# A change to a kernel

A Trainium2 kernel in raw Bass. Each change is traced through the code before it is run; then its result is given, and at the end why.

## The inputs

From the reference program:

~~~python
D_MODEL = 1024
BATCH = 1
SEQ = 256
DEPTH = 1
N_HEADS = 8
QK_NOPE_DIM = 64
QK_ROPE_DIM = 32
V_HEAD_DIM = 64
Q_LORA_RANK = 256
KV_LORA_RANK = 128
ATTN_WIDTH = N_HEADS * V_HEAD_DIM
CONV_WIDTH = 512
CONV_K = 3
N_BRANCH = 2
BRANCH_WIDTH = 512
D_FF = 2816
N_SUB = 3
ROPE_THETA = 10000.0
Q_BLOCK = 128
EPS = 1e-6
IN_COLS = Q_LORA_RANK + KV_LORA_RANK + QK_ROPE_DIM + 3 * CONV_WIDTH + N_BRANCH * D_MODEL
GRID_W = 64
HEAD_DIM_A = 128
N_Q_HEADS_A = 8
N_KV_HEADS_A = 2
HEAD_DIM_B = 64
N_HEADS_PER_DIL = 4
DIL_PAIRS = ((128, 1), (512, 4), (2048, 16))
N_HEADS_B = N_HEADS_PER_DIL * len(DIL_PAIRS)
BAND_BLOCK = 64
N_REL_BUCKETS = 32
REL_MAX_DIST = 1024
D_FF_2 = 4 * D_MODEL
D_PLE = 256
NORM_EPS = 1e-6
NEG_INF = -1e30
SPLIT_SIZES = (
    N_Q_HEADS_A * HEAD_DIM_A,
    N_KV_HEADS_A * HEAD_DIM_A,
    N_KV_HEADS_A * HEAD_DIM_A,
    N_HEADS_B * HEAD_DIM_B,
    N_HEADS_B * HEAD_DIM_B,
    N_HEADS_B * HEAD_DIM_B,
    D_MODEL,
    D_MODEL,
)
def setup_inputs(seed=0):
    out = dict(first_inputs(seed))
    for name, value in second_inputs(seed + 1).items():
        if name != "x":
            out[name + "_2"] = value
    return out
def setup_inputs(seed=0):
    import zlib
    import numpy as np
    out = dict(_drawn_inputs(seed))
    spreads = {}
    factors = {'b_ada': 2.871,
     'q_a_norm': 8.0,
     'kv_a_norm': 8.0,
     'q_norm_nope': 8.0,
     'k_norm_nope': 8.0,
     'q_norm_rope': 8.0,
     'k_norm_rope': 8.0,
     'norm_mix_g_2': 7.644,
     'b_gate_2': 21.684,
     'q_norm_g_2': 8.0,
     'k_norm_g_2': 8.0,
     'norm_ple_g_2': 200.0,
     'norm_mlp_g_2': 5.835,
     'p_2': 3.428,
     'w_ple_gate_2': 4.888,
     'w_ple_2': 3.437}
    for name, (base, spread) in spreads.items():
        noise = np.random.default_rng([zlib.crc32(name.encode()), seed]).standard_normal(out[name].shape)
        drawn = base * np.exp(spread * noise) if base else spread * noise
        out[name] = __import__('jax').numpy.asarray(drawn.astype(out[name].dtype))
    for name, factor in factors.items():
        out[name] = (out[name] * factor).astype(out[name].dtype)
    return out
~~~

## The kernel

This version passes the check below. Parts that the changes do not touch are left out, as marked.

~~~python
from contextlib import ExitStack
import concourse.bass as bass
from concourse import mybir
F32 = mybir.dt.float32
F32R = mybir.dt.float32r
I32 = mybir.dt.int32
ALU = mybir.AluOpType
ACT = mybir.ActivationFunctionType
AX = mybir.AxisListType
P = 128
S = 256
T = S // P
D = 1024
KD = D // P
N = 512
EPS = 1e-6
UNIT = 4 * N
SLOTS = 3
D_FF = 2816
FG = 256
GROUPS = D_FF // FG
D_FF_2 = 4096
GROUPS_2 = D_FF_2 // N
H = 8
NOPE, ROPE = 64, 32
QK = NOPE + ROPE
Q_LORA, KV_LORA = 256, 128
C0 = Q_LORA + KV_LORA + ROPE
MLA_SCALE = float(QK) ** -0.5
CH = 512
HA, HKV, DA = 8, 2, 128
HB, DB, NG = 4, 64, 3
# ... lines 33 to 42 left out
ADA = 3 * 3 * KD
PAIRS = KD
ADA_FIRST = 2 * KD
ADA_RING3 = 6 * KD
RING4, RING = 4, 3
FIRST = 4
# ... lines 49 to 53 left out
U_BRC, U_BRA, U_WO = 51, 53, 55
# ... lines 55 to 80 left out
def build(nc, A, out):
    ctx = ExitStack()
    with ctx:
        def sb(name, shape, dt=F32):
            return ctx.enter_context(nc.sbuf_tensor(name, shape, dt))
        signals = {}
        def sig(name):
            if name not in signals:
                signals[name] = ctx.enter_context(nc.semaphore(name))
            return signals[name]
# ... lines 91 to 97 left out
        ident = sb("ident", [P, P])
        ones = sb("ones", [P, P])
        cols = sb("cols", [P, NCOLS])
        rows = sb("rows", [P, NROWS])
        mod = sb("mod", [P, ADA])
# ... lines 103 to 109 left out
        nm = sb("nm", [P, 16])
        den = sb("den", [P, 16])
# ... lines 112 to 118 left out
            def take(self, n):
                a = arena[:, self.at:self.at + n]
                self.at += n
                assert self.at <= 19968
                return a
        def shaped(ap, pattern, **kw):
            return ap.rearrange(pattern, **kw)
        sp = Space()
        xn = shaped(sp.take(T * D), "p (t d) -> p t d", t=T)
        hy = shaped(sp.take(KD * S), "p (k s) -> p k s", k=KD)
# ... lines 129 to 135 stand in the diff
        gain_row = sp.take(D)
        psig = shaped(sp.take(T * D), "p (t d) -> p t d", t=T)
        trig_at = 19968 - 2 * 2 * T * ROPE
        tables = shaped(arena[:, trig_at:19968], "p (w u t r) -> p w u t r", w=2, u=2, t=T)
        YP = ctx.enter_context(nc.psum_tensor("YP", [P, 4 * N], F32))
        GP = ctx.enter_context(nc.psum_tensor("GP", [P, 2 * N], F32))
        TP = ctx.enter_context(nc.psum_tensor("TP", [P, 2 * N], F32))
        def bank(ps, n):
            return ps[:, n * N:(n + 1) * N]
        def pair(ps, n=0):
# ... lines 146 to 178 left out
        w_hi, w_lo, w_used = sig("unit_hi"), sig("unit_lo"), sig("unit_used")
        dma_ada = [sig(f"ada_loaded{i}") for i in range(RING4)]
        pair_loaded = [sig(f"ada_pair_loaded{i}") for i in range(4)]
        ada_done = sig("ada_done")
        def col(name, k=0, n=1):
            a = COLS[name][0] + k
            return cols[:, a:a + n]
# ... lines 186 to 191 stand in the diff
        def two(n0, k):
# ... lines 193 to 195 left out
        hidT = two(0, 4)
        cT = two(0, 3)
        oT, ocT = two(0, 4), two(2048, 4)
        obT, mT2 = two(0, 2), two(0, 8)
        pT = two(2048, 2)
        mT = (hT_hi, hT_lo)
        oaT = (hT_hi, hT_lo)
        sp = Space()
# ... lines 204 to 230 left out
        sp = Space()
# ... lines 232 to 253 left out
        sp = Space(12288)
# ... lines 255 to 260 left out
        turn = shaped(sp.take(2 * T * 16), "p (u t r) -> p u t r", u=2, t=T)
        junk = shaped(arena[:, 2048:4096], "p (t d) -> p t d", t=T)
        xT = shaped(arena[:, 2048:4096], "p (k s) -> p k s", k=KD)
# ... lines 264 to 317 left out
        def _(pool):
# ... lines 319 to 345 left out
            pool.wait_ge(ada_done, ADA)
# ... lines 347 to 360 left out
        def _(pe):
            def passes(out_ap, xT, k, t, slot, at, width, start, stop):
                tok = slice(t * P, (t + 1) * P)
                hi, lo = whi[:, slot, at:at + width], wlo[:, slot, at:at + width]
                nc.tensor.matmul(out_ap, xT[0][:, k, tok], hi, start=start, stop=False)
                nc.tensor.matmul(out_ap, xT[0][:, k, tok], lo, start=False, stop=False)
                return nc.tensor.matmul(out_ap, xT[1][:, k, tok], hi, start=False, stop=stop)
            def project(u, xT, nk, outs, width=N, each=None):
                for k in range(nk):
                    if k % 4 == 0:
                        pe.wait_ge(w_lo, u + k // 4 + 1)
                    if each is not None:
                        pe.wait_ge(sig(each[0]), each[1] + k + 1)
                    for t in range(T):
                        last = passes(outs[t][:, 0:width], xT, k, t, (u + k // 4) % SLOTS, (k % 4) * N, width,
# ... lines 376 to 389 stand in the diff
                        if phase < 3:
# ... lines 391 to 399 left out
            def project_by_unit(phase, u, outs):
                for half in range(2):
                    pe.wait_ge(w_lo, u + half + 1)
# ... lines 403 to 411 left out
            def project_first(phase, u, outs, insert, width=N):
                for t in range(T):
                    for k in range(KD):
                        if (t, k) == insert:
                            turn_tile(phase, 1)
                        if t == 0 and k % 4 == 0:
                            pe.wait_ge(w_lo, u + k // 4 + 1)
                        pe.wait_ge(sig(f"h{t}"), ready(phase, t, k))
                        last = passes(outs[t][:, 0:width], (hT_hi, hT_lo), k, t, (u + k // 4) % SLOTS, k % 4 * N, width,
# ... lines 421 to 434 stand in the diff
                    if (t, n) == by_tile[-1] and phase is not None:
# ... lines 436 to 442 stand in the diff
                    if (t, n) != by_tile[-1]:
                        last.then_inc(sig("y_part"), 1)
            def project_tiles(u, xT, nk, outs, phase=None, at=None):
                for t in range(T):
                    for k in range(nk):
                        if t == 0 and k % 4 == 0:
                            pe.wait_ge(w_lo, u + k // 4 + 1)
# ... lines 450 to 461 left out
            def swiglu(f, u0):
                hid_ready, hidT_ready, turned_h = sig("hid"), sig("hidT"), sig("hid_turned")
                past = GROUPS * f
                def up(v, slot, half):
                    pe.wait_ge(w_lo, v + 1)
# ... lines 467 to 471 left out
                def turn(i):
                    pe.wait_ge(hid_ready, i + (past + 1))
                    for k in range(2):
                        for t in range(T):
# ... lines 476 to 488 stand in the diff
                    if k:
                        pe.wait_ge(w_lo, k + 1)
                    pe.wait_ge(sig("h0"), k + 1)
                    for i, g in enumerate(PIECES if k == 0 else range(FIRST)):
                        if k == 0 and i < FIRST - 1:
                            pe.wait_ge(sig("first_wlo"), i + 1)
                        elif k == 0:
                            pe.wait_ge(w_lo, 1)
                        if k == 0 and g == 1:
                            pe.wait_ge(sig("xT"), KD // 2)
# ... lines 499 to 516 left out
                if f == 0:
# ... lines 518 to 523 left out
                    first_rows(1)
# ... lines 525 to 532 stand in the diff
                    turn(0)
                    up(u0 + 3, (u0 + 3) % SLOTS, 1)
# ... lines 535 to 546 stand in the diff
                                  halves(GP), halves(TP))
            x_hl = (hT_hi, hT_lo)
            pe.wait_ge(sig("c_loaded"), 16)
            pe.wait_ge(sig("ones_set"), 1)
# ... lines 551 to 558 left out
            for k in range(KD):
                for t in range(T):
                    last = nc.tensor.transpose(x_bank(0, k)[:, t * P:(t + 1) * P], xn[:, t, k * P:(k + 1) * P],
                                               ident[:, :])
                if k % 2:
                    last.then_inc(sig("turned0"), 1)
            for _ in range(WARM):
                nc.tensor.transpose(TP[:, 0:P], ident[:, :], ident[:, :])
# ... lines 567 to 573 stand in the diff
            pe.wait_ge(sig("x_part1"), summed(1, 0))
# ... lines 575 to 591 left out
            pe.wait_ge(w_lo, U_UQ + 1)
# ... lines 593 to 630 left out
            def some_chunks(a, b, waits):
                for m in range(a, b):
# ... lines 633 to 635 left out
                    if m < 16:
                        u, k, nk, xT = U_GATE + 4 + 2 * (m // 8), m % 8, KD, x_hl
                    else:
                        u, k, nk, xT = U_BRC + (m - 16) // 4, m % 4, 4, ocT
# ... lines 640 to 658 left out
            def scores(h):
# ... lines 660 to 662 left out
                ps = bank(GP, h % 2)
# ... lines 664 to 712 left out
            pe.wait_ge(sig("qkT_copied"), H)
            for h in range(H):
# ... lines 715 to 717 left out
            some_chunks(23, 24, fill_waits)
# ... lines 719 to 725 stand in the diff
                    for t in range(T):
                        last = nc.tensor.transpose(YP[:, k * S + t * P:k * S + (t + 1) * P],
# ... lines 728 to 742 stand in the diff
                    last = passes(bank(GP, t), x_hl, k, t, (U_WO + k // 4) % SLOTS, k % 4 * N, N, k == 0, k == KD - 1)
                if k % 4 == 3:
                    last.then_inc(w_used, 1)
            project_tiles(U_WO + 2, x_hl, KD, T01, 2, 7)
# ... lines 747 to 760 left out
            def class_chunk(u, k):
                if k % 4 == 0:
                    pe.wait_ge(w_lo, u + k // 4 + 1)
# ... lines 764 to 767 left out
            def chunk_of(u, k):
                if k % 4 == 0:
                    pe.wait_ge(w_lo, u + k // 4 + 1)
# ... lines 771 to 1009 left out
        def _(act):
# ... lines 1011 to 1016 left out
            def his(a, b):
                for v in range(a, b):
                    hi(v // SLOTS, v % SLOTS)
            def square(phase, t, n):
                act.wait_ge(sig(f"x_part{t}"), summed(phase, n))
                nc.scalar.activation(xn[:, t, part(n)], x[:, t, part(n)], ACT.Square, scale=1.0 / 32,
                                     accum_out=xs[:, 2 * n, t:t + 1]).then_inc(sig(f"squares{t}"), 1)
# ... lines 1024 to 1031 left out
            def shifted(phase, t, ks):
                act.wait_ge(sig("mod_ready"), phase)
                for k in ks:
                    act.wait_ge(sig(f"turned{t}"), turned(phase, t, k))
                    nc.scalar.activation(hy[:, k, tok(t)], x_bank(phase, k)[:, tok(t)], ACT.Identity,
                                         bias=mod[:, 24 * phase + k:24 * phase + k + 1], scale=modA[:, k:k + 1])\
# ... lines 1038 to 1042 left out
            def gained(phase, t, gain, ks=range(KD)):
                for k in ks:
                    act.wait_ge(sig(f"turned{t}"), turned(phase, t, k))
                    nc.scalar.activation(hT_hi[:, k, tok(t)], x_bank(phase, k)[:, tok(t)], ACT.Identity,
                                         scale=col(gain, k)).then_inc(sig(f"h_hi{t}"), 1)
            def scaled_hi(name, ready, base, ps, dst, n, gain, first=0):
                for k in range(first, n):
                    act.wait_ge(sig(ready), base + k // 2 + 1)
# ... lines 1051 to 1060 stand in the diff
                act.wait_ge(sig("bvec"), g + 1)
                n = min(SPAN, RUNS * RUN - g * SPAN)
                copy(bvec[0:HB, g * SPAN:g * SPAN + n], ps[0:HB, 0:n], "bvec_set")
            def first_gain(k):
                act.wait_ge(ada_done, 2 * k + 1)
# ... lines 1066 to 1068 left out
            def first_h(k):
                act.wait_ge(sig("modA"), k + 1)
                act.wait_ge(ada_done, 2 * k + 2)
                nc.scalar.activation(hy0[:, k, :], xT[:, k, :], ACT.Identity, bias=mod[:, k:k + 1],
                                     scale=modA[:, k:k + 1]).then_inc(sig("hy_ready0"), 1)
                act.wait_ge(sig("hy_ready0"), k + 1)
                nc.scalar.activation(hT_hi[:, k, :], hy0[:, k, :], ACT.Copy).then_inc(sig("h_hi0"), 1)
            def swiglu(f, u0):
                def silu_of(i, v):
                    act.wait_ge(w_used, v + 1)
                    if not isinstance(i, int) or i >= 1:
# ... lines 1080 to 1088 stand in the diff
                def first_silu_of(i):
                    if i < FIRST - 1:
# ... lines 1091 to 1096 left out
                def first_hi(i):
                    act.wait_ge(sig("hid_turned"), i + 1)
                    nc.scalar.activation(first_hidT(i)[0], first_turn(i).rearrange("p (k s) -> p k s", k=2),
                                         ACT.Copy).then_inc(sig("hidT_hi"), 1)
# ... lines 1101 to 1115 left out
                else:
                    his(u0 + 3, u0 + 4)
# ... lines 1118 to 1138 stand in the diff
            act.dma_start(cols[:, :], A["cols"]).then_inc(sig("consts"), 16)
            act.wait_ge(sig("c_spread"), 1)
            nc.scalar.activation(c_act[:, :], GP[:, :], ACT.Silu).then_inc(sig("c_act"), 1)
            act.wait_ge(sig("x_loaded0"), 16)
            nc.scalar.activation(junk[:, 0, :], x[:, 0, :], ACT.Square, accum_out=xs[:, 0, 0:1])\
# ... lines 1144 to 1150 left out
            def first_hi_piece(i):
                c = slice(PIECES[i] * N, (PIECES[i] + 1) * N)
                nc.scalar.activation(whi[:, 0, c], raw[:, 0, c], ACT.Copy)\
                    .then_inc(sig("first_whi") if i < FIRST - 1 else w_hi, 1)
# ... lines 1155 to 1161 left out
            act.wait_ge(sig("xT"), 1)
# ... lines 1163 to 1168 left out
            act.wait_ge(sig("xT"), KD // 2)
# ... lines 1170 to 1188 left out
            act.dma_start(bias_row[:, :], bvec[0:HB, :]).then_inc(sig("bias_row_stored"), 16)
            act.dma_start(causal[:, :], A["causal"]).then_inc(sig("table_loaded"), 16)
            his(36, 38)
            for t in range(T):
# ... lines 1193 to 1198 stand in the diff
            for k in range(3):
                nc.scalar.activation(cT[0][:, k, :], TP[:, k * S:(k + 1) * S], ACT.Identity,
                                     scale=col("q_a", k) if k < 2 else col("kv_a"))\
# ... lines 1202 to 1205 left out
            for t in range(T):
# ... lines 1207 to 1212 left out
                nc.scalar.activation(Kn[:, t, :, 0:NOPE], bank(GP, t).rearrange("p (h d) -> p h d", h=H),
                                     ACT.Copy).then_inc(sig("k_in"), 1)
            nc.scalar.activation(Qn[:, :, :, NOPE:QK], TP[:, 0:2 * 256].rearrange("p (t h d) -> p t h d", t=T, h=H),
                                 ACT.Copy).then_inc(sig("q_in"), 1)
# ... lines 1217 to 1238 left out
            nc.scalar.activation(gates[:, :, N:2 * N], pair(GP), ACT.Sigmoid).then_inc(sig("gate_set"), 1)
# ... lines 1240 to 1253 left out
            for r in range(2, H):
                heads_copy(r)
            act.wait_ge(w_used, U_GATE + 6)
# ... lines 1257 to 1274 stand in the diff
                act.wait_ge(sig("p_turned"), h + 1)
# ... lines 1276 to 1281 stand in the diff
            nc.scalar.activation(oT[0][:, 0:2, :], bank(TP, 0).rearrange("p (k s) -> p k s", k=2), ACT.Copy)\
                .then_inc(sig("oT_hi"), 1)
# ... lines 1284 to 1289 stand in the diff
            his(55, 56)
            his(56, 57)
            def merged_hi(a, b):
                for k in range(a, b):
# ... lines 1294 to 1301 stand in the diff
            his(58, 60)
# ... lines 1303 to 1318 left out
            act.dma_start(gates2[:, 0, :], A["b_gate"].partition_broadcast(P)).then_inc(sig("b_gate"), 16)
            act.dma_start(gates2[:, 1, :], A["b_gate"].partition_broadcast(P)).then_inc(sig("b_gate"), 16)
# ... lines 1321 to 1361 left out
            def exps_a(h):
                act.wait_ge(sig("ma_ready"), h + 1)
                if h >= 2:
                    act.wait_ge(sig("pa_turned"), h - 1)
                for t in range(T):
                    c = 2 * (h % 4) + t
                    last = nc.scalar.activation(pa[:, h % 2, t * S:(t + 1) * S],
                                                GP[:, (h % 2) * N + t * S:(h % 2) * N + (t + 1) * S], ACT.Exp,
                                                bias=nm[:, c:c + 1], scale=rs[:, t * HA + h:t * HA + h + 1],
                                                accum_out=den[:, c:c + 1])
                last.then_inc(sig("pa_ready"), 1)
            def exps_b(s):
                act.wait_ge(sig("mb_ready"), s + 1)
                c = 8 + s % 4
                nc.scalar.activation(pa[:, s % 2, 0:SEEN], pa[:, s % 2, 0:SEEN], ACT.Exp, bias=nm[:, c:c + 1],
                                     accum_out=den[:, c:c + 1]).then_inc(sig("pb_ready"), 1)
            exps_a(0)
            a_copy(8)
# ... lines 1380 to 1396 stand in the diff
                    scaled_tiles(ACT.Identity, zb[:, :, 3 * N:4 * N], pair(YP, 2), "z_copied", rs_class)
                if h == 3:
                    act.wait_ge(w_used, U_ZBH + 1)
                    scaled_tiles(ACT.Identity, zb[:, :, 4 * N:4 * N + 256], pair(YP, 2)[:, :, 0:256], "z_copied", rs_class)
# ... lines 1401 to 1414 stand in the diff
            copy(obT[0].rearrange("p k (j w) -> p k j w", w=T), ob_tokens, "obT_hi")
# ... lines 1416 to 1436 left out
            act.dma_start(gain_row[:, :], A["final_g"].partition_broadcast(P)).then_inc(sig("last_loaded"), 16)
            def relu(c, v):
                act.wait_ge(w_used, v)
                if not isinstance(c, int) or c >= 1:
                    act.wait_ge(sig("hid"), c + 2 * GROUPS)
                scaled_tiles(ACT.Relu, silu, group_out(c), "relu")
            def ff_hi(c):
                act.wait_ge(sig("hid_turned"), c + (2 * GROUPS + 1))
# ... lines 1445 to 1479 left out
            for i, (t, n) in enumerate(by_half):
# ... lines 1481 to 1484 left out
                nc.scalar.activation(psig[:, t, n * N:(n + 1) * N], bank(YP, 2 * n + t), ACT.Sigmoid,
                                     scale=xs[:, 3, t:t + 1]).then_inc(sig("pgate"), 1)
# ... lines 1487 to 1490 left out
        def _(dve):
            steps = [0]
            def link(ins):
                steps[0] += 1
                ins.then_inc(sig("dve_step"), 1)
                dve.wait_ge(sig("dve_step"), steps[0])
# ... lines 1497 to 1505 left out
            def los(a, b):
                for v in range(a, b):
                    lo(v // SLOTS, v % SLOTS)
# ... lines 1509 to 1593 left out
            def scaled_lo(name, ready, base, ps, dst, n, gain, first=0):
                for k in range(first, n):
                    dve.wait_ge(sig(ready), base + k - k % 2 + 2)
                    src = ps[:, k * S:(k + 1) * S]
                    if gain is None:
                        ins = nc.vector.tensor_tensor(dst[1][:, k, :], src, dst[0][:, k, :].bitcast(F32), ALU.subtract)
                    else:
# ... lines 1601 to 1616 stand in the diff
                    dve.wait_ge(sig("y_part"), part_count(phase, i))
                elif i == 0:
                    dve.wait_ge(w_used, used - 2)
                y = bank_of(t, n)
                if sub is not None:
# ... lines 1622 to 1626 left out
            def ada_block(slot, q, dst):
                dve.wait_ge(dma_ada[slot], q * 16 + 16)
                w = ada_slots[slot]
                nc.vector.tensor_tensor_reduce(w, w, silu_c[0], 1.0, 0.0, ALU.mult, ALU.add, dst)\
                    .then_inc(ada_done, 1)
            def ada_pair(m):
                dve.wait_ge(pair_loaded[m % 4], 16 * (m // 4) + 16)
                for j in range(2):
                    w = ada_pairs[:, m % 4, j, :]
                    n = KD * (1 - j) + m
                    nc.vector.tensor_tensor_reduce(w, w, c_act[:, :], 1.0, col("b_ada", n), ALU.mult, ALU.add,
                                                   mod[:, n:n + 1]).then_inc(ada_done, 1)
# ... lines 1639 to 1679 left out
            def swiglu(f, u0):
                def hidden(i):
                    dve.wait_ge(sig("silu"), i + (GROUPS * f + 1))
                    if not isinstance(i, int) or i >= 1:
# ... lines 1684 to 1693 stand in the diff
                per = RING4 if f == 0 else RING
                ada0 = ADA_FIRST + RING4 * (1 - FIRST) if f == 0 else ADA - 3 * RING
                def ada_of(i, j):
                    if f == 0:
                        ada_block(j, i - (FIRST - 1), mod4[:, j:j + 1])
                    else:
                        ada_block(j, i + (ada0 - ADA_RING3) // RING + (ADA_RING3 - ADA_FIRST) // RING4, mod4[:, j:j + 1])
                def ada_keep(i, skip=0):
                    dve.wait_ge(ada_done, i * per + (ada0 + per))
# ... lines 1703 to 1709 stand in the diff
                    if with_ada:
                        ada_of(i, 0)
                    hidden(i)
                    lo(*b)
                    if with_ada:
                        ada_of(i, 1)
                    lo(*c)
                    hidden_lo(i)
                    if with_ada:
                        for j in range(2, per):
                            ada_of(i, j)
                        ada_keep(i)
# ... lines 1722 to 1725 left out
                def first_hidden_lo(i):
                    dve.wait_ge(sig("hidT_hi"), i + 1)
                    hi_, lo_ = first_hidT(i)
                    nc.vector.tensor_tensor(lo_, first_turn(i).rearrange("p (k s) -> p k s", k=2),
                                            hi_.bitcast(F32), ALU.subtract).then_inc(sig("hidT"), 1)
                if f == 0:
# ... lines 1732 to 1744 left out
                    for j in range(RING4):
# ... lines 1746 to 1752 stand in the diff
                    hidden(0)
                    los(u0 + 4, u0 + 5)
                    ada_of(0, 1)
                    hidden_lo(0)
                    ada_of(0, 2)
# ... lines 1758 to 1777 stand in the diff
                    ada_block(r % RING, (ADA_RING3 - ADA_FIRST) // RING4 + r // RING, mod[:, n:n + 1])
# ... lines 1779 to 1792 left out
            def first_lo_piece(i):
# ... lines 1794 to 1796 left out
                else:
                    dve.wait_ge(w_hi, 1)
                    dve.wait_ge(sig("first_wlo"), FIRST - 1)
                nc.vector.tensor_tensor(wlo[:, 0, c], raw[:, 0, c], whi[:, 0, c].bitcast(F32), ALU.subtract)\
                    .then_inc(sig("first_wlo") if i < FIRST - 1 else w_lo, 1)
# ... lines 1802 to 1823 left out
            for k in range(KD):
                split(1, 1, [k])
                if k % 2:
                    lo_piece(35, k // 2)
            los(36, 38)
            dve.wait_ge(sig("c0_copied"), 2)
            parts = ((0, Q_LORA), (Q_LORA, KV_LORA), (Q_LORA + KV_LORA, ROPE))
            for j, (a, w) in enumerate(parts):
                for t in range(T):
                    ins = nc.vector.tensor_tensor_reduce(
                        gated[:, t, a:a + w], cqkv[:, t, a:a + w], cqkv[:, t, a:a + w], 1.0, 0.0, ALU.mult, ALU.add,
# ... lines 1835 to 1840 left out
            for j, (a, w) in enumerate(parts):
                for t in range(T):
                    nc.vector.tensor_scalar(cqkv[:, t, a:a + w], cqkv[:, t, a:a + w],
                                            rs[:, 2 * j + t:2 * j + t + 1], None, ALU.mult)\
# ... lines 1845 to 1850 stand in the diff
                gain = col("q_a", k) if k < 2 else col("kv_a")
                nc.vector.scalar_tensor_tensor(cT[1][:, k, :], TP[:, k * S:(k + 1) * S], gain,
                                               cT[0][:, k, :].bitcast(F32), ALU.mult, ALU.subtract)\
# ... lines 1854 to 1866 left out
            nc.vector.tensor_tensor(xv[:, :, :], xv[:, :, :], pair(GP), ALU.mult).then_inc(sig("u_set"), 1)
# ... lines 1868 to 1897 left out
            nc.vector.tensor_tensor(qr, ropa[:, :, :, :], ropb[:, :, :, :], ALU.add).then_inc(sig("qk_ready"), 1)
# ... lines 1899 to 1914 left out
            def masked_max(h):
                dve.wait_ge(sig("s_ready"), h + 1)
                if h == 0:
                    dve.wait_ge(sig("table_loaded"), 16)
# ... lines 1919 to 1925 stand in the diff
                settle()
                nc.vector.tensor_scalar(nm[:, c:c + 2], mx[:, c:c + 2], -MLA_SCALE, None, ALU.mult)\
# ... lines 1928 to 1934 stand in the diff
                    ins = nc.vector.tensor_scalar(On[:, t, h * 64:(h + 1) * 64], YP[:, a:a + 64],
                                                  rden[:, c + t:c + t + 1], None, ALU.mult)
                ins.then_inc(sig("o_set"), 1)
            def branch_c(n):
                dve.wait_ge(w_used, U_BRC + n + 1)
                dve.wait_ge(sig("gate_set"), 3 + n)
                nc.vector.tensor_tensor(merged[:, :, n * N:(n + 1) * N], pair(YP),
                                        gates[:, :, D + n * N:D + (n + 1) * N], ALU.mult).then_inc(sig("brc"), 1)
# ... lines 1943 to 1945 left out
            masked_max(0)
            masked_max(1)
            ada_some(57, 58)
# ... lines 1949 to 1959 stand in the diff
                    los(52 + h // 2, 53 + h // 2)
                if h == 2:
                    ada_some(60, 61)
                if h == 6:
                    dve.wait_ge(sig("oT_hi"), 1)
                    nc.vector.tensor_tensor(oT[1][:, 0:2, :], bank(TP, 0).rearrange("p (k s) -> p k s", k=2),
                                            oT[0][:, 0:2, :].bitcast(F32), ALU.subtract).then_inc(sig("oT"), 2)
            for k in (2, 3):
                dve.wait_ge(sig("oT_hi"), k)
                nc.vector.tensor_tensor(oT[1][:, k, :], o_bank(k), oT[0][:, k, :].bitcast(F32), ALU.subtract)\
# ... lines 1970 to 1976 stand in the diff
                                             ALU.mult))
# ... lines 1978 to 1994 stand in the diff
            residual(2, 0, 0, U_WO + 4, gtbank, 1)
# ... lines 1996 to 2261 left out
    for b, (g, phase) in enumerate(((0, -1), (0, 0), (0, 1), (1, 0), (2, 0))):
# ... lines 2263 to 2273 left out
        per = UNIT // blocks.shape[2]
# ... lines 2275 to 2372 left out
~~~

## The check

Each version is built for the chip and then run in the instruction-level simulator with its race detector on. The run must end, and the outputs must be finite and agree with the reference within bounds. A version can fail by a data race, a semaphore race, a deadlock, NaN or inf, wrong values, a read of memory that it has not written, or a refusal by the build. The simulator fills memory that was never written with NaN and refuses most reads of bytes that still belong to an earlier tile. The race detector takes semaphore waits and drains, with what follows from them, as order. Queue order serves between TensorE's matmuls and transposes, except in the row-tile case below; on another engine it does not order a compute instruction's write after an earlier compute instruction's read, whatever the distance. It also counts as data races, when nothing orders them, two engines on one PSUM bank and 32-partition quadrant, reads included; two matmuls from different row tiles of one tiling mode into one bank and quadrant; and two Pool instructions in which different Q7 cores both read or both write the same 16 partitions, the cores being counted from each operand's start partition. A wait on an engine's compute instruction covers its earlier compute instructions. Most reads of SBUF or PSUM bytes last written under another tensor's name are refused, padding included.

## Change 1, to the kernel above

~~~diff
--- before.py
+++ after.py
@@ -129,7 +129,7 @@
         silu = shaped(sp.take(T * N), "p (t n) -> p t n", t=T)
         hid = shaped(sp.take(T * N), "p (t n) -> p t n", t=T)
         ytmp = shaped(sp.take(T * N), "p (t n) -> p t n", t=T)
-        diag = shaped(sp.take(D), "p (k n) -> p k n", k=KD)
+        sp.take(D)
         gate_b = sp.take(D)
         pe_out = shaped(sp.take(T * D), "p (t d) -> p t d", t=T)
         pT32 = shaped(sp.take(2 * S), "p (k s) -> p k s", k=2)
@@ -186,6 +186,7 @@
         def row(name):
             a, b = ROWS[name]
             return rows[:, a:b]
+        gate_dram = nc.dram_tensor("gate_rows", [3, D], F32, kind="Internal").ap()
         bias_row = nc.dram_tensor("bias_row", [HB, RUNS * RUN], F32, kind="Internal").ap()
         bias_dram = nc.dram_tensor("bias_scratch", [P, HB * RUNS * RUN], F32, kind="Internal").ap()
         hT_hi, hT_lo = hT[:, 0], hT[:, 1]
@@ -376,14 +377,15 @@
                                       k == 0, k == nk - 1)
                     if k % 4 == 3:
                         last.then_inc(w_used, 1)
-            def rows_unit(v, slot, xT, k0, nk, start, stop):
+            def rows_unit(v, slot, xT, k0, nk, start, stop, js=(0, 1)):
                 pe.wait_ge(w_lo, v + 1)
-                for j in range(2):
+                for j in js:
                     for t in range(T):
                         for n in range(2):
                             last = passes(bank(YP, 2 * t + n), xT, k0 + j, t, slot, (2 * j + n) * N, N,
                                           start and j == 0, stop and j == 1)
-                last.then_inc(w_used, 1)
+                if 1 in js:
+                    last.then_inc(w_used, 1)
             def turn_tile(phase, t):
                 for k in range(KD):
                     if k % 4 == 0:
@@ -421,14 +423,7 @@
                                       k == 0, k == KD - 1)
                         if t == T - 1 and k % 4 == 3:
                             last.then_inc(w_used, 1)
-            def spread_gate(sub, half, ps):
-                pe.wait_ge(sig("diag"), KD * (sub + 1))
-                pe.wait_ge(sig("ones_set"), 1)
-                for k in range(4):
-                    last = nc.tensor.matmul(ps[:, k * P:(k + 1) * P], ones[:, :], diag[:, 4 * half + k, :],
-                                            start=True, stop=True)
-                last.then_inc(sig("gate_spread"), 1)
-            def last_rows(units, xT, phase=None):
+            def last_rows(units, xT, phase=None, k0=0):
                 for v in units:
                     pe.wait_ge(w_lo, v + 1)
                 for t, n in by_tile:
@@ -436,7 +431,7 @@
                         turn_tile(phase, 0)
                     for m, v in enumerate(units):
                         for j in range(2):
-                            last = passes(bank(YP, 2 * t + n), xT, 2 * m + j, t, v % SLOTS, (2 * j + n) * N, N,
+                            last = passes(bank(YP, 2 * t + n), xT, k0 + 2 * m + j, t, v % SLOTS, (2 * j + n) * N, N,
                                           False, v == units[-1] and j == 1)
                         if (t, n) == by_tile[-1]:
                             last.then_inc(w_used, 1)
@@ -476,13 +471,18 @@
                             last = nc.tensor.transpose(TP[:, k * S + t * P:k * S + (t + 1) * P],
                                                        hid[:, t, k * P:(k + 1) * P], ident[:, :])
                     last.then_inc(turned_h, 1)
-                def group(i, q_of, start):
+                def group(i, q_of, last=False):
                     (qa, sa), (qb, sb_), (qc, sc) = q_of
                     up(qa * SLOTS + sa, sa, 0)
                     up(qb * SLOTS + sb_, sb_, 1)
                     pe.wait_ge(hidT_ready, i + past)
-                    rows_unit(qc * SLOTS + sc, sc, hidT, 0, 2, start, False)
-                    turn(i)
+                    if last:
+                        rows_unit(qc * SLOTS + sc, sc, hidT, 0, 2, False, False, (0,))
+                        turn(i)
+                        rows_unit(qc * SLOTS + sc, sc, hidT, 0, 2, False, False, (1,))
+                    else:
+                        rows_unit(qc * SLOTS + sc, sc, hidT, 0, 2, False, False)
+                        turn(i)
                 def places(i):
                     return [(i + (u0 - 1 + j) // SLOTS, (u0 - 1 + j) % SLOTS) for j in range(3)]
                 def first_up(k):
@@ -525,8 +525,8 @@
                     pe.wait_ge(hidT_ready, 3)
                     first_turns(3)
                     first_rows(2)
-                    with pe.Fori(FIRST, GROUPS) as i:
-                        group(i, places(i), False)
+                    with pe.Fori(FIRST, GROUPS - 1) as i:
+                        group(i, places(i))
                 else:
                     project_first(2, u0, [bank(TP, 0), bank(TP, 1)], (1, 0))
                     up(u0 + 2, (u0 + 2) % SLOTS, 0)
@@ -535,12 +535,11 @@
                     pe.wait_ge(hidT_ready, past + 1)
                     rows_unit(u0 + 4, (u0 + 4) % SLOTS, hidT, 0, 2, True, False)
                     turn(1)
-                    with pe.Fori(2, GROUPS) as i:
-                        group(i, places(i), False)
-                spread_gate(2 * f, 0, bank(TP, 1))
-                spread_gate(2 * f, 1, bank(GP, 0))
+                    with pe.Fori(2, GROUPS - 1) as i:
+                        group(i, places(i))
+                group(GROUPS - 1, places(GROUPS - 1), True)
                 pe.wait_ge(hidT_ready, past + GROUPS)
-                last_rows([u0 + 32], hidT, 3 if f else None)
+                last_rows([u0 + 32], hidT, 3 if f else None, 2)
             def halves(ps):
                 return [bank(ps, 0), bank(ps, 1)]
             Y01, Y23, G01, T01 = ([bank(YP, 0), bank(YP, 1)], [bank(YP, 2), bank(YP, 3)],
@@ -567,7 +566,6 @@
             swiglu(0, U_FFN[0])
             pe.wait_ge(sig("tab_ext"), 1)
             pe.wait_ge(sig("bias_in"), 64)
-            pe.wait_ge(sig("gate_row"), 2)
             bias_row(0, bank(GP, 0))
             pe.wait_ge(sig("x_part0"), summed(1, 1))
             bias_row(1, bank(YP, 1))
@@ -719,7 +717,6 @@
             pe.wait_ge(sig("o_set"), H)
             heads_back(3).then_inc(sig("o_turned"), 1)
             project(U_BRA, oT, 4, G01, N, ("oT", 0))
-            project(U_BRA + 1, oT, 4, T01)
             def merged_turn(half):
                 pe.wait_ge(sig("merged"), half + 1)
                 for k in range(4 * half, 4 * half + 4):
@@ -728,15 +725,18 @@
                                                    merged[:, t, k * P:(k + 1) * P], ident[:, :])
                     if k % 2:
                         last.then_inc(sig("m_turned"), 1)
-            pe.wait_ge(sig("brc"), 2)
-            merged_turn(0)
-            for half in range(2):
-                spread_gate(1, half, bank(YP, 2 + half))
+            pe.wait_ge(w_lo, U_BRA + 2)
+            for k in range(4):
+                if k == 3:
+                    pe.wait_ge(sig("brc"), 2)
+                    merged_turn(0)
+                for t in range(T):
+                    last = passes(bank(TP, t), oT, k, t, (U_BRA + 1) % SLOTS, k * N, N, k == 0, k == 3)
+            last.then_inc(w_used, 1)
             for k in range(KD):
                 if k % 4 == 0:
                     pe.wait_ge(w_lo, U_WO + k // 4 + 1)
                 if k == 3:
-                    pe.wait_ge(sig("gate_row"), 4)
                     merged_turn(1)
                 pe.wait_ge(sig("mT"), k + 1)
                 for t in range(T):
@@ -1051,10 +1051,14 @@
                     nc.scalar.activation(dst[:, k, :], ps[:, k * S:(k + 1) * S], ACT.Copy if gain is None else
                                          ACT.Identity, scale=1.0 if gain is None else col(gain, k))\
                         .then_inc(sig(name), 1)
-            def gate_copy(sub, half, ps):
-                act.wait_ge(sig("gate_spread"), 2 * sub + half + 1)
-                nc.scalar.activation(gate_b[:, half * N:(half + 1) * N], ps[:, 0:N], ACT.Copy)\
-                    .then_inc(sig("gate_row"), 1)
+            def store_gate(sub):
+                act.wait_ge(sig("gate_cols"), sub + 1)
+                g = 24 * sub + 16
+                act.dma_start(gate_dram[sub].rearrange("(k p) -> p k", p=P), mod[:, g:g + KD])\
+                    .then_inc(sig("gate_stored"), 16)
+            def spread_gate(sub):
+                act.wait_ge(sig("gate_stored"), 16 * (sub + 1))
+                act.dma_start(gate_b[:, :], gate_dram[sub:sub + 1].partition_broadcast(P)).then_inc(sig("gate_row"), 16)
             def copy(dst, src, name):
                 nc.scalar.activation(dst, src, ACT.Copy).then_inc(sig(name), 1)
             def bias_copy(g, ps):
@@ -1080,9 +1084,9 @@
                         act.wait_ge(sig("hid"), i + GROUPS * f)
                     nc.scalar.activation(silu[:, :, 0:FG], group_out(i)[:, :, 0:FG], ACT.Silu)\
                         .then_inc(sig("silu"), 1)
-                def hidden_hi(i):
+                def hidden_hi(i, k0=0):
                     act.wait_ge(sig("hid_turned"), i + (GROUPS * f + 1))
-                    nc.scalar.activation(hidT[0][:, 0:2, :], TP[:, 0:2 * S].rearrange("p (k s) -> p k s", k=2),
+                    nc.scalar.activation(hidT[0][:, k0:k0 + 2, :], TP[:, 0:2 * S].rearrange("p (k s) -> p k s", k=2),
                                          ACT.Copy).then_inc(sig("hidT_hi"), 1)
                 def places(i):
                     return [(i + (u0 + 2 + j) // SLOTS, (u0 + 2 + j) % SLOTS) for j in range(3)]
@@ -1118,21 +1122,27 @@
                     silu_of(0, u0 + 1)
                     his(u0 + 4, u0 + 5)
                     hidden_hi(0)
-                with act.Fori(1 if f else FIRST, GROUPS - 1) as i:
+                def group(i):
                     a, b, c = places(i)
                     hi(*a)
                     silu_of(i, i * 3 + u0)
                     hi(*b)
                     hi(*c)
                     hidden_hi(i)
+                with act.Fori(1 if f else FIRST, 6) as i:
+                    group(i)
+                store_gate(2 * f)
+                with act.Fori(6, 8) as i:
+                    group(i)
+                spread_gate(2 * f)
+                with act.Fori(8, GROUPS - 1) as i:
+                    group(i)
                 i = GROUPS - 1
                 a, b, c = places(i)
                 hi(*a)
                 silu_of(i, i * 3 + u0)
                 hi(*b)
-                hidden_hi(i)
-                gate_copy(2 * f, 0, bank(TP, 1))
-                gate_copy(2 * f, 1, bank(GP, 0))
+                hidden_hi(i, 2)
                 hi(*c)
             act.dma_start(c_row, A["c"]).then_inc(sig("c_loaded"), 16)
             act.dma_start(ident[:, :], A["ident"]).then_inc(sig("consts"), 16)
@@ -1193,6 +1203,7 @@
                 act.wait_ge(w_used, U_C0 + 2)
                 copy(cqkv[:, t, :], bank(YP, t)[:, 0:C0], "c0_copied")
             his(38, 40)
+            store_gate(1)
             act.wait_ge(w_used, U_XV + 2)
             copy(xv[:, :, :], pair(YP, 2), "xv_copied")
             act.wait_ge(sig("latents_turned"), 1)
@@ -1257,18 +1268,17 @@
             nc.scalar.activation(gates[:, :, 2 * N:3 * N], pair(YP), ACT.Sigmoid).then_inc(sig("gate_set"), 1)
             def exps(h):
                 act.wait_ge(sig("m_ready"), h + 1)
+                c = 2 * (h % 4)
                 nc.scalar.activation(probs[:, h % 2, 0:P], probs[:, h % 2, 0:P], ACT.Exp,
-                                     bias=nm[:, 2 * (h % 2):2 * (h % 2) + 1], scale=MLA_SCALE,
-                                     accum_out=den[:, 2 * (h % 2):2 * (h % 2) + 1])
+                                     bias=nm[:, c:c + 1], scale=MLA_SCALE,
+                                     accum_out=den[:, c:c + 1])
                 nc.scalar.activation(probs[:, h % 2, P:384], probs[:, h % 2, P:384], ACT.Exp,
-                                     bias=nm[:, 2 * (h % 2) + 1:2 * (h % 2) + 2], scale=MLA_SCALE,
-                                     accum_out=den[:, 2 * (h % 2) + 1:2 * (h % 2) + 2]).then_inc(sig("p_ready"), 1)
+                                     bias=nm[:, c + 1:c + 2], scale=MLA_SCALE,
+                                     accum_out=den[:, c + 1:c + 2]).then_inc(sig("p_ready"), 1)
             exps(0)
             exps(1)
             his(51, 52)
             for h in range(H):
-                if 1 <= h < H - 1:
-                    exps(h + 1)
                 if h == 3:
                     act.wait_ge(w_used, U_GATE + 8)
                     copy(gates[:, :, 3 * N:4 * N], pair(YP), "gate_raw")
@@ -1276,6 +1286,8 @@
                 if h >= 2:
                     act.wait_ge(sig("o_ready"), h - 1)
                 copy(probsT[:, h % 2, :], bank(TP, h % 2)[:, 0:384], "pT_copied")
+                if h + 2 < H:
+                    exps(h + 2)
                 if h in (1, 3, 5):
                     his(52 + h // 2, 53 + h // 2)
             act.wait_ge(sig("o_turned"), 1)
@@ -1284,6 +1296,7 @@
             for k in (2, 3):
                 act.wait_ge(sig("o_turned"), k)
                 copy(oT[0][:, k, :], o_bank(k), "oT_hi")
+            spread_gate(1)
             act.wait_ge(sig("gate_raw"), 1)
             nc.scalar.activation(gates[:, :, 3 * N:4 * N], gates[:, :, 3 * N:4 * N], ACT.Sigmoid)\
                 .then_inc(sig("gate_set"), 1)
@@ -1294,8 +1307,6 @@
                     act.wait_ge(sig("m_turned"), k // 2 + 1)
                     copy(mT[0][:, k, :], YP[:, k * S:(k + 1) * S], "mT_hi")
             merged_hi(0, 4)
-            for half in range(2):
-                gate_copy(1, half, bank(YP, 2 + half))
             his(57, 58)
             merged_hi(4, KD)
             act.dma_start(tabs_a[:, 0:2, :, :], A["axial"]).then_inc(sig("table_loaded"), 16)
@@ -1380,17 +1391,16 @@
             a_copy(9)
             exps_a(1)
             a_copy(10)
+            his(107, 108)
             for h in range(HA):
-                if h == 0:
-                    his(107, 108)
-                elif h + 1 < HA:
-                    exps_a(h + 1)
-                else:
-                    exps_b(0)
                 act.wait_ge(sig("pa_turned"), h + 1)
                 if h >= 2:
                     act.wait_ge(sig("oa_ready"), h - 1)
                 copy(paT[:, h % 2, 0:N], bank(TP, h % 2), "paT_copied")
+                if h + 2 < HA:
+                    exps_a(h + 2)
+                else:
+                    exps_b(h + 2 - HA)
                 if h == 1:
                     act.wait_ge(w_used, U_ZB + 8)
                     act.wait_ge(sig("rs_class"), 16 * 4)
@@ -1401,14 +1411,14 @@
                 if h in (2, 4, 6):
                     his(107 + h // 2, 108 + h // 2)
             for s in range(HB * T):
-                if s + 1 < HB * T:
-                    exps_b(s + 1)
                 act.wait_ge(sig("pb_turned"), s + 1)
                 if s < 2:
                     act.wait_ge(sig("oa_ready"), HA - 1 + s)
                 else:
                     act.wait_ge(sig("ob_ready"), s - 1)
                 copy(paT[:, s % 2, 0:SEEN], bank(TP, s % 2), "pbT_copied")
+                if s + 2 < HB * T:
+                    exps_b(s + 2)
                 if s in b_units:
                     his(b_units[s], b_units[s] + 1)
             act.wait_ge(sig("ob_turned"), 1)
@@ -1601,16 +1611,15 @@
                         ins = nc.vector.scalar_tensor_tensor(dst[1][:, k, :], src, col(gain, k),
                                                              dst[0][:, k, :].bitcast(F32), ALU.mult, ALU.subtract)
                     ins.then_inc(sig(name), 1)
-            def diagonals(sub, factor):
+            def gate_columns(sub, factor):
                 g = 24 * sub + 16
-                link(nc.vector.tensor_tensor(mod[:, g:g + 8], mod[:, g:g + 8], col("b_ada", g, 8), ALU.add))
-                for k in range(KD):
-                    nc.vector.tensor_scalar(diag[:, k, :], ident[:, :], mod[:, g + k:g + k + 1], factor,
-                                            ALU.mult, ALU.mult).then_inc(sig("diag"), 1)
+                link(nc.vector.tensor_tensor(mod[:, g:g + KD], mod[:, g:g + KD], col("b_ada", g, KD), ALU.add))
+                nc.vector.tensor_scalar(mod[:, g:g + KD], mod[:, g:g + KD], factor, None, ALU.mult)\
+                    .then_inc(sig("gate_cols"), 1)
             def residual(phase, t, n, used, bank_of, sub):
                 i = (by_tile if phase % 2 else by_half).index((t, n))
                 if sub is not None and i == 0:
-                    dve.wait_ge(sig("gate_row"), 2 * sub + 2)
+                    dve.wait_ge(sig("gate_row"), 16 * (sub + 1))
                 if i == 3:
                     dve.wait_ge(w_used, used)
                 elif phase % 2 or i == 2:
@@ -1684,10 +1693,10 @@
                         dve.wait_ge(sig("hid_turned"), i + GROUPS * f)
                     nc.vector.tensor_tensor(hid[:, :, 0:FG], silu[:, :, 0:FG], group_out(i)[:, :, FG:2 * FG], ALU.mult)\
                         .then_inc(sig("hid"), 1)
-                def hidden_lo(i):
+                def hidden_lo(i, k0=0):
                     dve.wait_ge(sig("hidT_hi"), i + (GROUPS * f + 1))
-                    nc.vector.tensor_tensor(hidT[1][:, 0:2, :], TP[:, 0:2 * S].rearrange("p (k s) -> p k s", k=2),
-                                            hidT[0][:, 0:2, :].bitcast(F32), ALU.subtract)\
+                    nc.vector.tensor_tensor(hidT[1][:, k0:k0 + 2, :], TP[:, 0:2 * S].rearrange("p (k s) -> p k s", k=2),
+                                            hidT[0][:, k0:k0 + 2, :].bitcast(F32), ALU.subtract)\
                         .then_inc(sig("hidT"), 1)
                 def places(i):
                     return [(i + (u0 + 2 + j) // SLOTS, (u0 + 2 + j) % SLOTS) for j in range(3)]
@@ -1703,7 +1712,7 @@
                     at = i * per + ada0
                     nc.vector.tensor_copy(mod[:, at + skip:at + per] if isinstance(i, int) else mod[:, bass.ds(at, per)],
                                           mod4[:, skip:per]).then_inc(sig("mod_kept"), 1)
-                    dve.wait_ge(sig("mod_kept"), i + (GROUPS - FIRST + 1) * f + (1 if f else 2 - FIRST))
+                    dve.wait_ge(sig("mod_kept"), i + (GROUPS - FIRST) * f + (1 if f else 2 - FIRST))
                 def group(i, with_ada):
                     a, b, c = places(i)
                     lo(*a)
@@ -1746,7 +1755,10 @@
                         ada_of(FIRST - 1, j)
                     ada_keep(FIRST - 1)
                     rope_tables()
-                    with dve.Fori(FIRST, GROUPS - 1) as i:
+                    with dve.Fori(FIRST, FIRST + 1) as i:
+                        group(i, True)
+                    gate_columns(0, 0.5)
+                    with dve.Fori(FIRST + 1, GROUPS - 1) as i:
                         group(i, True)
                 else:
                     los(u0 + 3, u0 + 4)
@@ -1758,20 +1770,21 @@
                     ada_keep(0, 1)
                     with dve.Fori(1, 3) as i:
                         group(i, True)
+                    gate_columns(2, 0.5)
                     axial_tables()
                     with dve.Fori(3, GROUPS - 1) as i:
                         group(i, False)
                 i = GROUPS - 1
                 a, b, c = places(i)
                 lo(*a)
-                diagonals(2 * f, 0.5)
+                if f == 0:
+                    ada_last(0, 2)
                 hidden(i)
-                if f == 0:
-                    for j in range(per):
-                        ada_of(i, j)
-                    ada_keep(i)
-                hidden_lo(i)
                 lo(*b)
+                hidden_lo(i, 2)
+            def ada_last(a, b):
+                for j in range(a, b):
+                    ada_block(j, GROUPS - FIRST, mod[:, ADA_RING3 - RING4 + j:ADA_RING3 - RING4 + j + 1])
             def ada_some(a, b):
                 for n in range(a, b):
                     r = n - ADA_RING3
@@ -1845,6 +1858,8 @@
                         .then_inc(sig("latents" if j < 2 else "krope"), 1)
             link(nc.vector.memset(uT[:, :, 0:2], 0.0))
             los(38, 40)
+            ada_last(2, RING4)
+            gate_columns(1, 1.0)
             ada_some(48, 52)
             dve.wait_ge(sig("cT_hi"), 3)
             for k in range(3):
@@ -1919,7 +1934,7 @@
                 if h >= 2:
                     dve.wait_ge(sig("p_turned"), h - 1)
                 ps = bank(GP, h % 2)
-                c = 2 * (h % 2)
+                c = 2 * (h % 4)
                 for t, (a, b) in enumerate(((0, P), (P, 384))):
                     step(nc.vector.tensor_tensor_reduce(probs[:, h % 2, a:b], ps[:, a:b], causal[:, a:b], 1.0, MASKED,
                                                         ALU.add, ALU.max, mx[:, c + t:c + t + 1]))
@@ -1928,7 +1943,7 @@
                     .then_inc(sig("m_ready"), 1)
             def heads_out(h):
                 dve.wait_ge(sig("o_ready"), h + 1)
-                c = 2 * (h % 2)
+                c = 2 * (h % 4)
                 link(nc.vector.reciprocal(rden[:, c:c + 2], den[:, c:c + 2]))
                 for t in range(T):
                     a = (2 + h % 2) * N + t * 64
@@ -1949,11 +1964,11 @@
             los(50, 51)
             ada_some(58, 60)
             for h in range(H):
+                if h + 2 < H:
+                    masked_max(h + 2)
                 if h == 4:
                     branch_c(0)
                 heads_out(h)
-                if h + 2 < H:
-                    masked_max(h + 2)
                 if h == 0:
                     los(51, 52)
                 if h in (1, 3, 5):
@@ -1970,7 +1985,6 @@
                     .then_inc(sig("oT"), 1)
             branch_c(1)
             ada_some(61, 62)
-            diagonals(1, 1.0)
             def merge(n):
                 dve.wait_ge(w_used, U_BRA + n + 1)
                 link(nc.vector.tensor_tensor(gated[:, :, :], pair((GP, TP)[n]), gates[:, :, n * N:(n + 1) * N],
@@ -1978,17 +1992,17 @@
             def merged_add(n):
                 nc.vector.tensor_tensor(merged[:, :, n * N:(n + 1) * N], merged[:, :, n * N:(n + 1) * N],
                                         gated[:, :, :], ALU.add).then_inc(sig("merged"), 1)
-            los(55, 56)
             dve.wait_ge(sig("brc"), 2)
             merge(0)
             merged_add(0)
-            los(56, 57)
+            los(55, 56)
+            scaled_lo("mT", "mT_hi", 0, YP, mT, 4, None)
             dve.wait_ge(sig("merged"), 1)
             merge(1)
-            scaled_lo("mT", "mT_hi", 0, YP, mT, 4, None)
             merged_add(1)
+            los(56, 57)
+            scaled_lo("mT", "mT_hi", 0, YP, mT, KD, None, 4)
             ada_some(62, 64)
-            scaled_lo("mT", "mT_hi", 0, YP, mT, KD, None, 4)
             los(57, 59)
             dve.wait_ge(ada_done, ADA - KD)
             modulate(2, 2)
~~~

### Trace

1. Hunks in order.
 - `diag` becomes a bare `sp.take(D)`. `gate_dram` [3, D] is added.
 - `rows_unit` gains `js`. PE `spread_gate` is removed. `last_rows` gains `k0`.
 - PE `group` gains `last`. The loops end at GROUPS-1, and group 10 is issued apart with `last=True`. The `gate_row` waits on PE go.
 - BRA+1 is unrolled, with `merged_turn(0)` inside it at k=3.
 - ACT: `gate_copy` becomes `store_gate` and `spread_gate` by DMA. `hidden_hi` gains `k0`. The Fori is split at 6 and 8.
 - ACT: `nm`/`den` columns go to `2*(h%4)`. `exps`, `exps_a` and `exps_b` move after the copies.
 - DVE: `diagonals` becomes `gate_columns`. The `gate_row` wait becomes 16*(sub+1), and the `mod_kept` offset changes.
 - DVE: `ada_last` is new, called as (0,2) and (2,4). `gate_columns(1, 1.0)` moves up beside `ada_last(2, RING4)`. `masked_max` precedes `heads_out`. The merge order changes.

2. Space and shapes. `sp.take(D)` keeps the offsets, so no total grows. In `store_gate`, `gate_dram[sub].rearrange("(k p) -> p k")` is [128, 8], matching `mod[:, g:g+8]`. The DMA stores single elements, which is slow but legal. `gate_dram[sub:sub+1].partition_broadcast(P)` writes `gate_b`; the helper's handling of the leading 1 is not printed. The read waits `gate_stored` at 16*(sub+1), one DMA per sub in sequence, so the full count means landed.

3. Group 10 on PE. `places(10)` gives units u0+29, u0+30, u0+31. `rows_unit(..., (0,))` uses hidT chunk 0, `turn(10)` fills TP, then `(1,)` uses chunk 1 and increments `w_used` once. Could the new hidT overwrite chunk 1 first? `hidden_hi(i, 2)` and `hidden_lo(i, 2)` write chunks 2 and 3, and `last_rows(..., 2)` reads `k0 + j` = 2, 3. The order is closed by the different chunks.

4. Circularity around group 10. ACT does `hi(*a)`, silu, `hi(*b)` (u0+33, slot of u0+30), `hidden_hi`, `hi(*c)` (slot of u0+31). u0+30 is freed by `up(qb)`, before `turn(10)`. u0+31 is freed after `turn(10)`, and PE needs only `hid` for that turn. DVE does `lo(a)`, two ada blocks, `hidden(10)`, `lo(b)`, `hidden_lo`. `lo(b)` needs `hi(b)`, which does not depend on `hidden_lo`. No cycle.

5. Counts of `mod_kept`. For f=0: keep at i=3 gives 1, with wait 3+2-4=1; i=4..9 give 2..7. Group 10 no longer keeps, so f=0 ends at 7. For f=1, i=0 waits 0+(11-4)+1 = 8. Exact.

6. Gate columns 16..23 for sub 0. For f=0, ada0 = 16+4*(1-4) = 4, and `ada_keep(i)` writes at 4i+4: i=3 writes 16..19, i=4 writes 20..23. `gate_columns(0, 0.5)` follows `Fori(FIRST, FIRST+1)`, that is i=4, whose `ada_keep` ends with `dve.wait_ge(sig("mod_kept"), ...)`. The write is waited for before the read. For sub 2, g=64 and ada0 = 72-9 = 63. i=0 keeps 64, 65, i=1 keeps 66..68, i=2 keeps 69..71. The call follows `Fori(1, 3)`, again behind `mod_kept`. Both close. Inside, the add is linked before the scale, and the scale's `gate_cols` orders the ACT store.

7. Gate columns 40..47 for sub 1. i=9 writes 40..43. 44..47 come from `ada_last`, target `ADA_RING3 - RING4 + j` = 44+j, q = 7 as the old `ada_of(10, j)`. Columns 44, 45 are written before `hidden(10)` in the feed-forward, with many waits afterwards. Columns 46, 47 are written by `ada_last(2, RING4)`, and the next line is `gate_columns(1, 1.0)`. Is there a wait between them?
 - `ada_block` is `dve.wait_ge(dma_ada[slot], q * 16 + 16)`, then `tensor_tensor_reduce(..., dst).then_inc(ada_done, 1)`. The wait precedes the write and is on the DMA.
 - `ada_last` adds nothing after it.
 - `gate_columns` starts with `link(nc.vector.tensor_tensor(mod[:, g:g+KD], mod[:, g:g+KD], col(...), ADD))`, with g = 40. `link` issues the instruction first and waits on `dve_step` afterwards, so it orders the add before the scale, not the reduces before the add.
 - The last reduce writes mod[:, 47] and increments only `ada_done`; DVE does not wait on `ada_done` here.
 So the add reads and rewrites columns 46 and 47 with no semaphore between it and their writers on the same engine. The Trainium skill, in "VectorE: DVE Perf Modes", states that the DRAIN does not make a same-engine read-after-write safe and that a [P,1] statistic used by the next instruction was read stale. Column 47 is such an accumulator output.

8. Could another wait cover it? Column 46 is followed by the wait for `dma_ada[3]`, whose DMA was issued by another queue. For that wait to cover column 46, the DMA would have to depend on that reduce. It is block q=7 of slot 3, whose refill condition is the earlier reading of slot 3, not the reduce into 46. Column 47's own reduce has nothing at all after it before the add. Elsewhere the code takes care: `modulate(2, 2)` is preceded by `dve.wait_ge(ada_done, ADA - KD)`, and the old `diagonals(1, 1.0)` came long after 44..47 were kept behind `mod_kept`. The change dropped that cover.

9. Attention order. ACT `exps(h+2)` waits `m_ready` h+3. DVE `masked_max(h+2)` waits `s_ready` h+3 and `p_turned` h+1, and now comes before `heads_out(h)`. `den`/`nm` columns 2*(h%4) keep h and h+2 apart within 0..7 of 16; the A branch already uses such columns. Widths of `mx` and `rden` are left out. The PE side of `scores` is left out too.

10. Merge. PE at BRA+1, k=3, waits `merged` 1; DVE gets there after `w_used` U_BRA+1, set before. `los(55,56)` and mT 0..3 follow, then `merge(1)` needs the last BRA+1 passes, issued after `merged_turn(0)` with no dependency on mT. At WO k=3 PE waits `merged` 2, which DVE reaches after the lo of k=0..3. ACT: `his(56,57)` needs slot of 53, freed by the first BRA. No cycle. YP banks 2, 3 lose the gate spread and hold only chunks 4..7.

11. Whether `gate_b` at 8192..9215 is shared with another layout at the earlier DMA is in lines left out.

12. Forecast: one fault is certain on every schedule, the unordered write of mod[:, 47] and read of mod[:, 40:48] between two neighbouring VectorE instructions. It occurs in the straight-line code after the first feed-forward, before any output. No deadlock or count error is met earlier in the printed lines. The race detector should report it.

Verdict before the run: it fails with a data race (chance of passing: 7 in 100).

### Result

The version was refused by the build.

~~~text
ValueError: Your last dimension for gate_rows ap.ap=[[1, 128], [128, 8]] isn't contiguous! This results in O(n) DMAs for 1 element each. Fix or silence with `dma_start(..., allow_slow_non_contiguous=True)` or `with nc.allow_non_contiguous_dma(reason=...)`, which add [1, 1] padding
  line 1009, in build: @block.scalar
  line 1184, in _: swiglu(0, U_FFN[0])
  line 1134, in swiglu: store_gate(2 * f)
  line 1057, in store_gate: act.dma_start(gate_dram[sub].rearrange("(k p) -> p k", p=P), mod[:, g:g + KD])\
~~~

## Trying a fix

The build refuses `store_gate(0)`, reached from `swiglu(0, U_FFN[0])`. `rearrange("(k p) -> p k", p=P)` makes the DRAM side `[[1, 128], [128, 8]]`: 8 elements a row, 128 apart, so one-element runs. Step 2 wrongly called this legal. `store_gate` set it off, for all three rows. This repair is to store each partition's 8 values together, yet leave `gate_b` in `(k p)` order for `residual`. Reordering in the broadcast's DRAM source would strand single elements again; a ScalarE copy can reorder on chip. The columns `diag` had serve as staging at the old gate copies' places, after whatever the old writes followed; the ScalarE wait orders later ScalarE work. Separately, step 7's race needs `ada_done` 48 (`ADA_RING3`): 16 from the pairs, 32 from blocks up to column 47.

~~~diff
--- before.py
+++ after.py
@@ -130,5 +130,5 @@
         hid = shaped(sp.take(T * N), "p (t n) -> p t n", t=T)
         ytmp = shaped(sp.take(T * N), "p (t n) -> p t n", t=T)
-        sp.take(D)
+        gate_pk = sp.take(D)
         gate_b = sp.take(D)
         pe_out = shaped(sp.take(T * D), "p (t d) -> p t d", t=T)
@@ -1055,9 +1055,14 @@
                 act.wait_ge(sig("gate_cols"), sub + 1)
                 g = 24 * sub + 16
-                act.dma_start(gate_dram[sub].rearrange("(k p) -> p k", p=P), mod[:, g:g + KD])\
+                act.dma_start(gate_dram[sub].rearrange("(p k) -> p k", k=KD), mod[:, g:g + KD])\
                     .then_inc(sig("gate_stored"), 16)
             def spread_gate(sub):
-                act.wait_ge(sig("gate_stored"), 16 * (sub + 1))
-                act.dma_start(gate_b[:, :], gate_dram[sub:sub + 1].partition_broadcast(P)).then_inc(sig("gate_row"), 16)
+                act.wait_ge(sig("gate_stored"), 32 * sub + 16)
+                act.dma_start(gate_pk[:, :], gate_dram[sub:sub + 1].partition_broadcast(P))\
+                    .then_inc(sig("gate_stored"), 16)
+            def order_gate(sub):
+                act.wait_ge(sig("gate_stored"), 32 * sub + 32)
+                copy(shaped(gate_b, "q (k p) -> q k p", p=P), shaped(gate_pk, "q (p k) -> q k p", k=KD), "gate_row")
+                act.wait_ge(sig("gate_row"), sub + 1)
             def copy(dst, src, name):
                 nc.scalar.activation(dst, src, ACT.Copy).then_inc(sig(name), 1)
@@ -1135,5 +1140,4 @@
                 with act.Fori(6, 8) as i:
                     group(i)
-                spread_gate(2 * f)
                 with act.Fori(8, GROUPS - 1) as i:
                     group(i)
@@ -1144,5 +1148,7 @@
                 hi(*b)
                 hidden_hi(i, 2)
+                spread_gate(2 * f)
                 hi(*c)
+                order_gate(2 * f)
             act.dma_start(c_row, A["c"]).then_inc(sig("c_loaded"), 16)
             act.dma_start(ident[:, :], A["ident"]).then_inc(sig("consts"), 16)
@@ -1297,5 +1303,4 @@
                 act.wait_ge(sig("o_turned"), k)
                 copy(oT[0][:, k, :], o_bank(k), "oT_hi")
-            spread_gate(1)
             act.wait_ge(sig("gate_raw"), 1)
             nc.scalar.activation(gates[:, :, 3 * N:4 * N], gates[:, :, 3 * N:4 * N], ACT.Sigmoid)\
@@ -1308,6 +1313,8 @@
                     copy(mT[0][:, k, :], YP[:, k * S:(k + 1) * S], "mT_hi")
             merged_hi(0, 4)
+            spread_gate(1)
             his(57, 58)
             merged_hi(4, KD)
+            order_gate(1)
             act.dma_start(tabs_a[:, 0:2, :, :], A["axial"]).then_inc(sig("table_loaded"), 16)
             his(58, 60)
@@ -1620,5 +1627,5 @@
                 i = (by_tile if phase % 2 else by_half).index((t, n))
                 if sub is not None and i == 0:
-                    dve.wait_ge(sig("gate_row"), 16 * (sub + 1))
+                    dve.wait_ge(sig("gate_row"), sub + 1)
                 if i == 3:
                     dve.wait_ge(w_used, used)
@@ -1860,4 +1867,5 @@
             los(38, 40)
             ada_last(2, RING4)
+            dve.wait_ge(ada_done, ADA_RING3)
             gate_columns(1, 1.0)
             ada_some(48, 52)
~~~

Every store now writes runs of 8, and every broadcast reads a whole row. `gate_stored` reaches 32 per gate and `gate_row` 1, as the new waits count; the space total is unchanged. The wait at 48 closes the race on columns 46 and 47. Risks remain: the shape `partition_broadcast` gives for a leading 1, a left-out layout over the staging columns, left-out loads that wait for `ada_done`, and the change's new orders in attention. A pass is somewhat likelier than not. Chance of passing: 60 in 100.

The patched version failed with a data race.

~~~text
RaceCondition: Single-core race (core 0)
WRITE(arena) without proper synchronization with prior op WRITE(arena) that updates ada_loaded3 to 128, but this WRITE only waited on ada_loaded3 >= 112. The prior op is SDMA packets on SWDGE queue 0 (qPoolDynamic) engines 0,1,2,3,4,5,6,7,8,9,10,11,12,13,14,15 (#31 on engine 0).
Prior Instruction I-185 :  PL DMACopy out=[dt.float32@arena_set+16000:[[19968, 128], [1, 1024]], R64[Pool_bcreg0_lo:Pool_bcreg0_hi]] in=[dt.float32@in_ada_t_set:R[Pool_tmp_183][[1024, 128], [1, 1024]], R64[Pool_bcreg0_lo:Pool_bcreg0_hi]] queue=qPoolDynamic mode=Copy oob_is_err=True cce_op=AluOpType.bypass single_packet=False ant_dge_precooked=False  update:S[ada_loaded3]+=16
[cut]
~~~

### A second try, on top of the first

The run shows the refusal gone; a data race that it hid now appears. The prior write is a Pool DMA of `ada_t` into `arena` from column 16000, and it brings `ada_loaded3` to 128. `ada_block(3, GROUPS - FIRST)` waits for that count, 7 * 16 + 16, for column 47. The other write waited only for 112, block q = 6. The message is cut before naming it; likely it lays an attention buffer over the ring. The kernel above consumed q = 7 in group 10; the change deferred slots 2 and 3 to `ada_last(2, RING4)`, after the `los(38, 40)` of attention, so nothing earlier can have waited for 128. This repair is to consume both slots within the feed-forward. After `hidden(i)` is where the old blocks stood; waiting before the later writer would rest on an unseen line.

~~~diff
--- before.py
+++ after.py
@@ -1788,4 +1788,6 @@
                     ada_last(0, 2)
                 hidden(i)
+                if f == 0:
+                    ada_last(2, RING4)
                 lo(*b)
                 hidden_lo(i, 2)
@@ -1866,5 +1868,4 @@
             link(nc.vector.memset(uT[:, :, 0:2], 0.0))
             los(38, 40)
-            ada_last(2, RING4)
             dve.wait_ge(ada_done, ADA_RING3)
             gate_columns(1, 1.0)
~~~

VectorE again takes 128 of `ada_loaded3` before the last `hidT`, so work that follows the first feed-forward follows the load and its reduce. `ada_done` still goes 45 to 48 in order, and the wait for `ADA_RING3` still guards the gate columns. `lo(*b)` comes after two more loads, but the old order put all four blocks there. The remaining risk is a further fault in the change's attention order or merge, which the run may not have reached. Chance of passing: 72 in 100.

The patched version passed the check.

The pass confirms the contiguous rows and the earlier reads of slots 2 and 3 together; the patched version was not run on a chip. The change's `gate_columns` and its DMA route for the gates stay, but in the feed-forwards the broadcast is now issued after the last `hidden_hi` instead of before group 8, and it gains a copy. The second patch takes back the deferral of slots 2 and 3: all four blocks of q = 7 are read in group 10 again. The `ada_done` wait is now surplus, since `link(nc.vector.memset(...))` waits after the moved reduces. That an attention buffer met the ring was a guess at left-out lines, and how the later write follows the last `hidT` stands in left-out lines too.

## Why change 1 failed

In a raw Bass kernel like this one, the builder takes a DMA with a last dimension that is not contiguous only by explicit permission; that rule comes from its message. The Trainium skill's page "DMA: Bandwidth & Descriptors" states that such a dimension lowers to one descriptor per element and should be rearranged. Before the change no DMA carried the gates: PE spread `diag` over the partitions and ScalarE copied the result.

The second fault is one of lifetime. A slot filled by DMA may be given to another writer only after that DMA is known complete, as a wait for its full completion count shows, because its bytes can land until then, as the same page explains of the increment by 16. Before the change the blocks of group 10 supplied that wait, ahead of the `hidden_lo(i)` that the end of the feed-forward needs. Splitting them moved the wait for slots 2 and 3 past the end of the feed-forward. The message reports the race for slot 3; slot 2 was moved in the same way.

The trace in hindsight. Step 2 went wrong: it called the single-element store "slow but legal" and never asked whether the builder accepts it. Step 12 therefore ranked a race first where no program yet existed.

The hazard of steps 7 and 8 is real in the printed code, but no run reported it: the first try added a wait for it along with the repair of the store.

The race that did appear lay beside it. Step 8 looked at `dma_ada[3]` only as a possible cover for column 46. No step asked what becomes of slot 3 when its last read moves from group 10 into attention, where another layout may use the same `arena` columns.

To carry over. When a change to a raw Bass kernel adds a DMA through a rearranged DRAM view, write out its [step, count] pairs before tracing any ordering: a last step above 1, with a count above 1, is refused without explicit permission. When it moves the read of a DMA-filled slot later, check who else writes those bytes before the moved wait.
